# A change to a kernel

A Trainium2 kernel in raw Bass. Each change is traced through the code before it is run; then its result is given, and at the end why.

## The inputs

From the reference program:

~~~python
D_MODEL = 1024
BATCH = 1
SEQ = 512
DEPTH = 1
DEC_BATCH = 1
DEC_SEQ = 1024
PAST_LEN = 128
MIX_DIM = D_MODEL
POOL_WINDOWS = (2, 4, 8, 16)
N_POOL_GROUPS = len(POOL_WINDOWS)
POOL_DIM = MIX_DIM // 2
POOL_GROUP_DIM = POOL_DIM // N_POOL_GROUPS
N_HEADS = 8
QK_NOPE_DIM = 64
QK_ROPE_DIM = 32
V_HEAD_DIM = 64
ATTN_DIM = N_HEADS * V_HEAD_DIM
Q_LORA_RANK = 384
KV_LORA_RANK = 256
ROPE_THETA = 10000.0
Q_BLOCK = 128
IN_PROJ_DIM = POOL_DIM + Q_LORA_RANK + KV_LORA_RANK + QK_ROPE_DIM
N_EXPERTS = 16
CAPACITY_FACTOR = 2
FFN_HIDDEN = 512
LN_EPS = 1e-5
RMS_EPS = 1e-6
DEEPNORM_ALPHA = (2.0 * DEPTH) ** 0.25
DEEPNORM_BETA = (8.0 * DEPTH) ** -0.25
kernel_name = "hybrid_pool_mla_expert_choice_encoder"
_drawn_inputs = setup_inputs
def setup_inputs(seed: int = 0) -> dict:
    key = jax.random.key(seed)
    ks = jax.random.split(key, 24)
    f32 = jnp.float32
    L = DEPTH
    def nrm(k, shape, scale):
        return jax.random.normal(k, shape, f32) * scale
    return {
        "x_prompt": jax.random.normal(ks[0], (BATCH, SEQ, D_MODEL), f32),
        "x_sample": jax.random.normal(ks[1], (DEC_BATCH, DEC_SEQ, D_MODEL), f32),
        "ln_in_g": 1.0 + nrm(ks[2], (D_MODEL,), 0.02),
        "ln_in_b": nrm(ks[3], (D_MODEL,), 0.02),
        "w_in": nrm(ks[4], (L, D_MODEL, IN_PROJ_DIM), D_MODEL ** -0.5),
        "w_pool": nrm(ks[5], (L, N_POOL_GROUPS, POOL_GROUP_DIM, POOL_GROUP_DIM), POOL_GROUP_DIM ** -0.5),
        "pool_scale": 1.0 + nrm(ks[6], (L, POOL_DIM), 0.1),
        "q_norm_g": 1.0 + nrm(ks[7], (L, Q_LORA_RANK), 0.02),
        "w_uq": nrm(ks[8], (L, Q_LORA_RANK, N_HEADS * (QK_NOPE_DIM + QK_ROPE_DIM)), Q_LORA_RANK ** -0.5),
        "kv_norm_g": 1.0 + nrm(ks[9], (L, KV_LORA_RANK), 0.02),
        "w_ukv": nrm(ks[10], (L, KV_LORA_RANK, N_HEADS * (QK_NOPE_DIM + V_HEAD_DIM)), KV_LORA_RANK ** -0.5),
        "w_o": nrm(ks[11], (L, MIX_DIM, D_MODEL), MIX_DIM ** -0.5 * DEEPNORM_BETA),
        "ln1_g": 1.0 + nrm(ks[12], (L, D_MODEL), 0.02),
        "ln1_b": nrm(ks[13], (L, D_MODEL), 0.02),
        "w_router": nrm(ks[14], (L, D_MODEL, N_EXPERTS), D_MODEL ** -0.5),
        "w_gate": nrm(ks[15], (L, N_EXPERTS, D_MODEL, FFN_HIDDEN), D_MODEL ** -0.5),
        "w_up": nrm(ks[16], (L, N_EXPERTS, D_MODEL, FFN_HIDDEN), D_MODEL ** -0.5),
        "w_down": nrm(ks[17], (L, N_EXPERTS, FFN_HIDDEN, D_MODEL), FFN_HIDDEN ** -0.5 * DEEPNORM_BETA),
        "ln2_g": 1.0 + nrm(ks[18], (L, D_MODEL), 0.02),
        "ln2_b": nrm(ks[19], (L, D_MODEL), 0.02),
    }
def setup_inputs(seed=0):
    import zlib
    import numpy as np
    out = dict(_drawn_inputs(seed))
    spreads = {}
    factors = {'ln_in_b': 2.879,
     'q_norm_g': 8.0,
     'kv_norm_g': 8.0,
     'ln2_g': 24.351,
     'ln2_b': 23.88,
     'pool_scale': 4.472,
     'ln1_g': 2.677,
     'ln1_b': 3.73}
    for name, (base, spread) in spreads.items():
        noise = np.random.default_rng([zlib.crc32(name.encode()), seed]).standard_normal(out[name].shape)
        drawn = base * np.exp(spread * noise) if base else spread * noise
        out[name] = __import__('jax').numpy.asarray(drawn.astype(out[name].dtype))
    for name, factor in factors.items():
        out[name] = (out[name] * factor).astype(out[name].dtype)
    return out
~~~

## The kernel

This version passes the check below. Parts that the changes do not touch are left out, as marked.

~~~python
from contextlib import ExitStack
import concourse.bass as bass
from concourse import mybir
import numpy as np
F32, F32R, U32, I32 = mybir.dt.float32, mybir.dt.float32r, mybir.dt.uint32, mybir.dt.int32
ALU, ACT, AX = mybir.AluOpType, mybir.ActivationFunctionType, mybir.AxisListType
P = 128
D = 1024
S_SAMPLE, S_PROMPT = 1024, 512
T = S_SAMPLE + S_PROMPT
N_TILES = T // P
SAMPLE_TILES = S_SAMPLE // P
POOL_WINDOWS = (2, 4, 8, 16)
POOL_DIM, GROUP = 512, 128
N_HEADS, NOPE, ROPE, V_DIM = 8, 64, 32, 64
QK = NOPE + ROPE
Q_RANK, KV_RANK = 384, 256
# ... lines 18 to 24 left out
QT_, KVT_ = Q_RANK // P, KV_RANK // P
# ... lines 26 to 28 left out
    def sb(self, name, shape, dt=F32):
        return self.ctx.enter_context(self.nc.sbuf_tensor(name, shape, dt))
    def ps(self, name, shape=(P, 512)):
        return self.ctx.enter_context(self.nc.psum_tensor(name, list(shape), F32))
    def sem(self, name):
        self.sems.append(self.ctx.enter_context(self.nc.semaphore(name)))
        return self.sems[-1]
# ... lines 36 to 53 left out
def phase_project(nc, ident, dram):
    with ExitStack() as ctx:
        m = Scope(nc, ctx)
        x_in = m.sb("x_in", [P, 2, D])
        x0 = m.sb("x0", [P, 2, D])
# ... lines 59 to 77 left out
        qT, kvT = m.sb("qT", [P, QT_, 2 * P]), m.sb("kvT", [P, KVT_, 2 * P])
        kvT_hi, kvT_lo = m.sb("kvT_hi", [P, 2, KVT_, P], F32R), m.sb("kvT_lo", [P, 2, KVT_, P], F32R)
        krT = m.sb("krT", [P, 2 * P])
        uT = m.sb("uT", [P, 4, 2 * P])
# ... lines 82 to 104 left out
        N_BLOCKS = N_TILES // 2
        PAIRS = N_BLOCKS // 2
# ... lines 107 to 111 left out
        def _(sp):
# ... lines 113 to 139 left out
            def step(i, rows_of_tile, last=False):
                for b in range(2):
# ... lines 142 to 149 left out
                    cols = bass.ds(j * 2 * P, 2 * P)
# ... lines 151 to 262 left out
        def _(dve):
# ... lines 264 to 289 left out
            def scale_latents(j, s, position):
# ... lines 291 to 302 left out
                half = ROPE // 2
                both = k_rope[:, s, :].rearrange("p (d c) -> p d c", d=2)
# ... lines 305 to 438 left out
def phase_attention(nc, ident, dram):
    with ExitStack() as ctx:
        m = Scope(nc, ctx)
        BLK = 512
        PAIRS, BLOCKS, UNITS = N_HEADS // 2, 6, 12
        steps = [(b, [t]) if b % 3 < 2 else (b, [2 * t, 2 * t + 1])
                 for b in range(BLOCKS) for t in range(4 if b % 3 < 2 else 2)]
        STEPS, HALVES = len(steps), 2 * len(steps)
        first_step = [[b for b, _ in steps].index(b) for b in range(BLOCKS)]
        unit_of = [2 * b + tiles[0] // 2 for b, tiles in steps]
        last_step = [max(n for n in range(STEPS) if unit_of[n] == u) for u in range(UNITS)]
        V_STEP = 2
        def is_prompt(n):
            return steps[n][0] % 3 == 2
# ... lines 453 to 460 stand in the diff
        qn_hi, qn_lo = m.sb("qn_hi", [P, QT_, T], F32R), m.sb("qn_lo", [P, QT_, T], F32R)
        kvn_hi, kvn_lo = m.sb("kvn_hi", [P, KVT_, T], F32R), m.sb("kvn_lo", [P, KVT_, T], F32R)
        k_hi, k_lo = m.sb("k_hi", [P, 2, T], F32R), m.sb("k_lo", [P, 2, T], F32R)
        q_hi, q_lo = m.sb("q_hi", [P, 2, BLK], F32R), m.sb("q_lo", [P, 2, BLK], F32R)
        q_table, q_work, q_moved = m.sb("q_table", [P, S_SAMPLE]), m.sb("q_work", [P, BLK]), m.sb("q_moved", [ROPE, BLK])
        v_parts = m.sb("v_hi_lo", [P, N_TILES, 2, 2, V_DIM], F32R)
        v_raw = m.sb("v_raw", [P, N_TILES, 2, V_DIM])
        probs = m.sb("probs", [P, 2, S_SAMPLE])
# ... lines 469 to 480 stand in the diff
        u_in, sum_a, sum_b = m.sb("u_in", [P, W_MAX]), m.sb("window_a", [P, W_MAX]), m.sb("window_b", [P, W_MAX])
        inv_count = m.sb("inv_count", [P, S_SAMPLE])
        ps_s = [m.ps(f"ps_scores{s}", (P, 1024)) for s in range(2)]
        ps_t = [m.ps(f"ps_probsT{s}") for s in range(2)]
        ps_k = [ps_s[0][:, 0:BLK], ps_s[0][:, BLK:2 * BLK], ps_s[1][:, 0:BLK]]
        ps_q, ps_o = m.ps("ps_q"), m.ps("ps_o")
# ... lines 487 to 493 left out
        k_done, k_hi_done, k_lo_done = m.sem("b_k_done"), m.sem("b_k_hi_done"), m.sem("b_k_lo_done")
        q_done, q_rotated, q_shifted = m.sem("b_q_done"), m.sem("b_q_rotated"), m.sem("b_q_shifted")
# ... lines 496 to 503 stand in the diff
        PIECE = T // 2
        piece_raw = m.sb("piece_raw", [P, RING - 2, PIECE])
        pieces = [("kvT", kvn_hi, kvn_lo, k, c) for k in range(KVT_) for c in range(2)] \
            + [("krT", k_hi, k_lo, None, c) for c in range(2)] \
            + [("qT", qn_hi, qn_lo, k, c) for c in range(2) for k in range(QT_)]
# ... lines 509 to 512 left out
        def piece_views(n, part):
            _, hi, lo, k, c = pieces[n]
            buf = hi if part == "hi" else lo
            cols = slice(c * PIECE, (c + 1) * PIECE)
# ... lines 517 to 525 left out
        def _(sp):
# ... lines 527 to 529 left out
            def load_v(v_column):
                sp.dma_start(v_raw[:, :, :, :].rearrange("p t h v -> p t (h v)"), v_rows[:, :, bass.ds(v_column, 2 * V_DIM)]).then_inc(v_loaded, 16)
            def load_weights(q_column, head):
                sp.dma_start(wq_raw[:, :, :, :].rearrange("p t h c -> p t (h c)"),
                             w_q[:, :, bass.ds(q_column, 2 * QK)]).then_inc(wq_loaded, 16)
                for k in range(KVT_):
                    sp.dma_start(wk_raw[:, k, :, :], w_k[k][:, bass.ds(head, 2), 0:NOPE]).then_inc(wk_loaded, 16)
            load_weights(0, 0)
            for n, (name, _, _, k, c) in enumerate(pieces):
                if n >= RING:
                    sp.wait_ge(lat_lo_done, splits_before[n - RING + 1])
                cols = slice(c * PIECE, (c + 1) * PIECE)
                rows, n_rows = (slice(k * P, (k + 1) * P), P) if k is not None else (slice(0, 2 * ROPE), 2 * ROPE)
                sp.dma_start(raw_piece(n, n_rows), dram[name][rows, cols]).then_inc(lat_loaded[n % RING], 16)
# ... lines 544 to 546 left out
            def step(i, last=False):
                if not last:
                    at = [sp.snap((i + 1) * 2 * size) for size in (QK, 1, V_DIM)]
                    sp.wait_ge(v_lo_done, i + 1)
                    sp.wait_ge(w_lo_done, 2 * i + 2)
                    load_weights(*at[0:2])
                    load_v(at[2])
                for b in range(BLOCKS):
# ... lines 555 to 567 stand in the diff
            steps, loads = 1, 0
            pool.wait_ge(table_loaded, 16)
            for start, n in ((0, S_SAMPLE), (S_SAMPLE, S_PROMPT)):
                width = n + 2 * PAD
                if start:
                    pool.wait_ge(window_step, steps)
                    pool.memset(u_in[:, PAD + n:width], 0.0).then_inc(window_step, 1)
                    steps += 1
                for g, window in enumerate(POOL_WINDOWS):
                    pool.wait_ge(window_step, steps)
                    pool.wait_ge(d_stored, 16 * loads)
                    pool.dma_start(u_in[:, PAD:PAD + n], dram["uT"][g * GROUP:(g + 1) * GROUP, start:start + n]).then_inc(u_loaded, 16)
                    pool.dma_start(inv_count[:, 0:n], dram["inv_count"][g, start:start + n].partition_broadcast(P)).then_inc(count_loaded, 16)
# ... lines 581 to 584 left out
                    pool.tensor_tensor(dst[:, 1:width], u_in[:, 0:width - 1], u_in[:, 1:width], ALU.add).then_inc(window_step, 1)
                    steps += 1
                    reach, size = 1, 2
                    while size < window:
                        src, dst, other = dst, other, dst
                        half = size // 2
                        lo, hi = reach + half, width - (reach - 1) - half
                        pool.wait_ge(window_step, steps)
                        pool.tensor_tensor(dst[:, lo:hi], src[:, lo - half:hi - half], src[:, lo + half:hi + half], ALU.add).then_inc(window_step, 1)
# ... lines 594 to 596 left out
                    pool.wait_ge(window_step, steps)
                    pool.tensor_tensor(dst[:, body], dst[:, body], inv_count[:, 0:n], ALU.mult).then_inc(window_step, 1)
                    pool.wait_ge(window_step, steps + 1)
                    pool.tensor_tensor(dst[:, body], dst[:, body], u_in[:, body], ALU.subtract).then_inc(window_step, 1)
                    steps += 2
                    pool.wait_ge(window_step, steps)
                    pool.dma_start(dram["dT"][g * GROUP:(g + 1) * GROUP, start:start + n], dst[:, body]).then_inc(d_stored, 16)
            pool.wait_ge(d_stored, 16 * loads)
        @block.scalar
        def _(act):
            def round_weights(i):
                act.wait_ge(wk_loaded, 32 * (i + 1))
                act.wait_ge(k_done, 3 * i)
                act.activation(wk_hi[:, :, :], wk_raw[:, :, :, :].rearrange("p t h c -> p t (h c)"), ACT.Copy).then_inc(w_hi_done, 1)
                act.wait_ge(wq_widened, 4 * (i + 1))
                act.wait_ge(q_done, BLOCKS * i)
                act.activation(wq_hi[:, :, :, :], wq_wide[:, :, :, :], ACT.Copy).then_inc(w_hi_done, 1)
            round_weights(0)
            def round_pieces(first, after):
                for n in range(first, after):
                    act.wait_ge(lat_loaded[n % RING], 16 * (n // RING + 1))
                    for out, src, _ in piece_views(n, "hi"):
                        act.activation(out, src, ACT.Copy).then_inc(lat_hi_done, 1)
            def shift_rope(i, b):
                act.wait_ge(q_rotated, BLOCKS * i + b + 1)
                act.wait_ge(q_added, BLOCKS * i + b)
                act.activation(q_moved[:, :], q_work[ROPE:2 * ROPE, :], ACT.Copy).then_inc(q_shifted, 1)
            def round_q(i, b):
                act.wait_ge(q_added, BLOCKS * i + b + 1)
                if b != 0 or not isinstance(i, int) or i > 0:
                    act.wait_ge(s_done, STEPS * i + (first_step[b - 1] if b else first_step[-1] - STEPS))
                act.activation(q_hi[:, b % 2, :], q_work[:, :], ACT.Copy).then_inc(q_hi_done, 1)
            def round_probsT(i, n):
                unit = unit_of[n]
                for h in range(2):
                    act.wait_ge(o_done, UNITS * i + max(unit - 1, 0))
                    act.wait_ge(t_done, HALVES * i + 2 * n + h + 1)
                    act.activation(pT_hi[unit % 2][half_place(n, h)], ps_t[h][:, :].rearrange("p (k t) -> p k t", t=P),
                                   ACT.Copy).then_inc(t_hi_done, 1)
            def exponent(i, n):
                tiles = steps[n][1]
                act.wait_ge(t_done, HALVES * i + 2 * max(n - 1, 0))
                act.wait_ge(max_done, STEPS * i + n + 1)
                width = 2 * BLK // len(tiles)
                for x, t in enumerate(tiles):
                    last = act.activation(probs[:, n % 2, x * width:(x + 1) * width], ps_s[n % 2][:, x * width:(x + 1) * width],
                                          ACT.Exp, bias=neg_max[:, n % 2, x:x + 1], accum_out=row_sum[:, t:t + 1])
                last.then_inc(exp_done, 1)
            def copy_low(i, unit):
                act.wait_ge(o_done, UNITS * i + unit + 1)
                act.wait_ge(o_added, UNITS * i + unit)
                act.activation(o_low[:, :], ps_o[V_DIM:P, 0:2 * P], ACT.Copy).then_inc(o_low_copied, 1)
            def round_keys(i, blocks=range(3)):
                for blk in blocks:
                    act.wait_ge(k_done, 3 * i + blk + 1)
                    for head in range(2):
                        act.activation(k_hi[NOPE:P, head, blk * BLK:(blk + 1) * BLK],
                                       ps_k[blk][head * NOPE:(head + 1) * NOPE, :], ACT.Copy).then_inc(k_hi_done, 1)
            def round_v(i):
                act.wait_ge(v_loaded, 16 * (i + 1))
                act.wait_ge(o_done, UNITS * i)
                act.activation(v_parts[:, :, :, 0, :], v_raw[:, :, :, :], ACT.Copy).then_inc(v_hi_done, 1)
            def step(i, last=False):
                for n in range(STEPS):
                    for unit in finished_at(n):
                        copy_low(i, unit)
# ... lines 663 to 694 left out
        def _(dve):
            def widen_weights(i):
                dve.wait_ge(wq_loaded, 16 * (i + 1))
                dve.wait_ge(w_lo_done, 2 * i)
                half = ROPE // 2
# ... lines 700 to 715 left out
            def rotate(i, b):
                blk = b % 3
# ... lines 718 to 720 left out
                nc.vector.tensor_tensor(q_work[:, :], ps_q[:, :], q_table[:, position:position + BLK], ALU.mult).then_inc(q_rotated, 1)
            def add_rope(i, b):
                dve.wait_ge(q_shifted, BLOCKS * i + b + 1)
                nc.vector.tensor_tensor(q_work[0:ROPE, :], q_work[0:ROPE, :], q_moved[:, :], ALU.add).then_inc(q_added, 1)
# ... lines 725 to 727 left out
            def maximum(i, n):
                count = len(steps[n][1])
                dve.wait_ge(exp_done, STEPS * i + max(n - 1, 0))
                dve.wait_ge(s_done, STEPS * i + n + 1)
                nc.vector.tensor_reduce(neg_max[:, n % 2, 0:count], ps_s[n % 2][:, :].rearrange("p (x c) -> p x c", x=count),
                                        op=ALU.max, axis=AX.X, negate=True).then_inc(max_done, 1)
# ... lines 734 to 740 stand in the diff
                    nc.vector.tensor_tensor(pT_lo[unit % 2][at], ps_t[h][:, :].rearrange("p (k t) -> p k t", t=P),
                                            f32(pT_hi[unit % 2][at]), ALU.subtract).then_inc(t_lo_done, 1)
# ... lines 743 to 753 stand in the diff
                        dve.wait_ge(k_hi_done, 6 * i + 2 * blk + 2)
                        keep = (slice(NOPE, P), head, slice(blk * BLK, (blk + 1) * BLK))
                        nc.vector.tensor_tensor(k_lo[keep], ps_k[blk][head * NOPE:(head + 1) * NOPE, :], f32(k_hi[keep]),
# ... lines 757 to 802 left out
        def _(pe):
            def key_block(i, blk):
                if blk == 0:
                    pe.wait_ge(w_lo_done, 2 * i + 2)
                for k in range(KVT_):
                    cols = slice(blk * BLK, (blk + 1) * BLK)
# ... lines 809 to 811 left out
            def query_block(i, b):
                head, blk = b // 3, b % 3
# ... lines 814 to 817 left out
                for k in range(QT_):
                    cols = slice(blk * BLK, (blk + 1) * BLK)
# ... lines 820 to 822 left out
            def scores(i, n):
                b, tiles = steps[n]
# ... lines 825 to 827 left out
                pe.wait_ge(exp_done, STEPS * i + max(n - 1, 0))
                for x in range(2):
                    t, key = (tiles[x], S_SAMPLE) if is_prompt(n) else (tiles[0], x * BLK)
                    rows, cols = slice(t * P, (t + 1) * P), slice(key, key + BLK)
# ... lines 832 to 834 left out
            def transpose_probs(i, n):
                for h in range(2):
                    pe.wait_ge(exp_done, STEPS * i + n + 1)
                    pe.wait_ge(t_lo_done, HALVES * i + max(2 * n + h - 1, 0))
                    for k in range(4):
                        last = nc.tensor.transpose(ps_t[h][:, k * P:(k + 1) * P],
                                                   probs[:, n % 2, (4 * h + k) * P:(4 * h + k + 1) * P], ident[:, :])
                    last.then_inc(t_done, 1)
            def outputs(i, unit, part=0):
                head = unit // 6
                start, nk = (S_SAMPLE, S_PROMPT // P) if is_prompt(last_step[unit]) else (0, S_SAMPLE // P)
# ... lines 846 to 865 stand in the diff
            pe.wait_ge(lat_lo_done, splits_before[FIRST_QUERY_PIECES])
            query_block(0, 0)
            def step(i, last=False):
                for n in range(STEPS):
# ... lines 870 to 875 left out
                    if ahead and n == first_step[steps[n][0]]:
# ... lines 877 to 890 left out
class ExpertWeights:
    CHUNK, HALF, N_CHUNKS = 2048, FFN // 2, 6
# ... lines 893 to 895 left out
        self.dram = dram
# ... lines 897 to 901 left out
    def load(self, sp, e, c):
# ... lines 903 to 906 left out
        else:
            w = self.dram["w_gate" if c in self.GATE else "w_up"]
            cols = slice(c // 2 * self.HALF, (c // 2 + 1) * self.HALF)
            src = w[bass.ds(e, 1), :, cols].rearrange("e (k p) f -> p (e k) f", p=P)
            dst = self.raw[:, c, :].rearrange("p (k f) -> p k f", f=self.HALF)
        sp.dma_start(dst, src).then_inc(self.loaded[c], 16)
def phase_mix(nc, ident, dram, route, experts):
    with ExitStack() as ctx:
        m = Scope(nc, ctx)
        w_raw = experts.raw[:, :, :].rearrange("p c (h d) -> p (c h) d", d=D)
        w_hi = [experts.hi[k // 2][:, k % 2 * D:(k % 2 + 1) * D] for k in range(KD)]
# ... lines 918 to 924 stand in the diff
        stats, moments, rstd = m.sb("ln1_stats", [P, 2, 2, 6]), m.sb("ln1_moments", [P, 2, 2]), m.sb("ln1_rstd", [P, 2])
        half_neg, eps, carrier = m.sb("c_minus_half", [P, 1]), m.sb("c_eps", [P, 1]), m.sb("c_wait_carrier", [P, 1])
        x1T = m.sb("x1T", [P, KD, P])
# ... lines 928 to 930 left out
        SAMPLE_ROWS, PROMPT_ROWS, ROWS = slice(0, N_EXPERTS), slice(32, 32 + N_EXPERTS), 32 + N_EXPERTS
# ... lines 932 to 935 left out
        ps_mix = [m.ps(f"ps_mix{s}", (P, D)) for s in range(2)]
# ... lines 937 to 939 left out
        wp_scaled = m.sem("c_wp_scaled")
        d_loaded = [m.sem(f"c_d_loaded{s}") for s in range(2)]
        pool_done = m.sem("c_pool_done")
# ... lines 943 to 948 stand in the diff
        wo_done, summed, stats_part, stats_done = m.sem("c_wo_done"), m.sem("c_summed"), m.sem("c_stats_part"), m.sem("c_stats_done")
        eps_added, rstd_done, centred, scaled, x1_done = (m.sem("c_" + x) for x in ("eps_added", "rstd_done", "centred", "scaled", "x1_done"))
        acc_done = m.sem("c_acc_done")
# ... lines 952 to 963 left out
        def steps(eng, step):
# ... lines 965 to 969 left out
            for s in range(N_TILES - 2, N_TILES + 2):
                step(s)
        def has(s, lag):
            return not isinstance(s, int) or lag <= s < N_TILES + lag
        def rows_of(t):
            return PROMPT_ROWS if isinstance(t, int) and t >= SAMPLE_TILES else SAMPLE_ROWS
        @block.sync
        def _(sp):
            def load_mix(s, slot):
                cols = bass.ds(s * P, P)
# ... lines 980 to 985 stand in the diff
            sp.dma_start(pool_scale[:, :, :].rearrange("p g d -> p (g d)"),
                         dram["pool_scale"].partition_broadcast(P)).then_inc(consts_loaded, 16)
            load_mix(0, 0)
# ... lines 989 to 993 left out
            sp.dma_start(ln_g[:, :], dram["ln1_g"].partition_broadcast(P)).then_inc(ln_loaded, 16)
            sp.dma_start(ln_b[:, :], dram["ln1_b"].partition_broadcast(P)).then_inc(ln_loaded, 16)
            sp.dma_start(w_router[:, :, :], dram["w_router"].rearrange("(k p) e -> p k e", p=P)).then_inc(ln_loaded, 16)
            load_x0(1, 1)
            def step(s, slot=None):
# ... lines 999 to 1010 left out
                if has(s, 1):
                    t = s - 1
                    sp.wait_ge(x1_done, s)
                    sp.dma_start(dram["x1"][bass.ds(t * P, P), :], x1[:, 1 - slot, :]).then_inc(x1_stored[1 - slot], 16)
                    sp.wait_ge(acc_done, s)
                    sp.dma_start(dram["acc"][bass.ds(t * P, P), :], acc[:, 1 - slot, :]).then_inc(acc_stored[1 - slot], 16)
            steps(sp, step)
            for s in range(2):
                sp.wait_ge(x1_stored[s], 16 * N_TILES // 2)
                sp.wait_ge(acc_stored[s], 16 * N_TILES // 2)
        @block.gpsimd
        def _(pool):
# ... lines 1023 to 1030 left out
            def step(s, slot=None):
# ... lines 1032 to 1035 left out
                pool.tensor_tensor(rstd[:, slot:slot + 1], moments[:, slot, 1:2], eps[:, :], ALU.add).then_inc(eps_added, 1)
# ... lines 1037 to 1039 left out
                pool.tensor_tensor(x1[:, slot, :], x1[:, slot, :], ln_b[:, :], ALU.add).then_inc(x1_done, 1)
            steps(pool, step)
            for c in range(experts.EARLY):
                pool.wait_ge(experts.hi_done, c + 1)
                pool.tensor_tensor(experts.lo[c][:, :], experts.raw[:, c, :], f32(experts.hi[c][:, :]), ALU.subtract).then_inc(experts.lo_done, 1)
# ... lines 1045 to 1051 stand in the diff
            def round_pool(s, slot):
                act.wait_ge(pool_done, s + 1)
                act.activation(mix_hi[:, slot, 0:4, :], ps_t[0][:, :].rearrange("p (k t) -> p k t", t=P), ACT.Copy).then_inc(pool_hi_done, 1)
            round_attention(0, 0)
            for n, k in enumerate(K_ORDER):
                act.wait_ge(w_loaded[n], 16)
                act.activation(w_hi[k], w_raw[:, n, :], ACT.Copy).then_inc(w_hi_done, 1)
                if n == 1:
                    round_pool(0, 0)
            def step(s, slot=None):
                slot = s % 2 if slot is None else slot
                if has(s, 2):
                    act.wait_ge(logits_done, s - 1)
                    act.activation(logitsT[:, :], ps_r[0:N_EXPERTS, 0:P], ACT.Copy).then_inc(logits_copied, 1)
# ... lines 1066 to 1068 left out
                if has(s, 1):
                    if not isinstance(s, int) or s >= 3:
                        act.wait_ge(acc_stored[1 - slot], 16 * ((s - 1) // 2) if isinstance(s, int) else 8 * (s - 1 - (1 - slot)))
                    act.wait_ge(x1_done, s)
                    act.activation(acc[:, 1 - slot, :], x1[:, 1 - slot, :], ACT.Copy, scale=ALPHA).then_inc(acc_done, 1)
# ... lines 1074 to 1077 left out
                if has(s, 1):
                    for h in range(2):
# ... lines 1080 to 1082 left out
                        act.activation(x1T[:, 4 * h:4 * h + 4, :], ps_t[h][:, :].rearrange("p (k t) -> p k t", t=P),
                                       ACT.Copy).then_inc(t_copied, 1)
            steps(act, step)
            act.wait_ge(wo_done, N_TILES)
            for c in range(experts.EARLY):
                act.wait_ge(experts.loaded[c], 16)
# ... lines 1089 to 1094 stand in the diff
                                        ALU.subtract).then_inc(mix_lo_done, 1)
            def rest_pool(s, slot):
                dve.wait_ge(pool_hi_done, s + 1)
                nc.vector.tensor_tensor(mix_lo[:, slot, 0:4, :], ps_t[0][:, :].rearrange("p (k t) -> p k t", t=P),
# ... lines 1099 to 1107 stand in the diff
            dve.wait_ge(ln_loaded, 48)
            dve.wait_ge(filled, 6)
            now, buffer, n_steps = affT, 0, 0
# ... lines 1111 to 1134 left out
            def step(s, slot=None):
# ... lines 1136 to 1144 left out
                if has(s, 2):
                    dve.wait_ge(r_exp_done, s - 1)
                    nc.vector.reciprocal(e_inv[:, :], e_sum[:, :]).then_inc(r_inv_done, 1)
                    dve.wait_ge(r_inv_done, s - 1)
                    dve.wait_ge(aff_turned, s - 2)
                    nc.vector.tensor_scalar(affinity[:, rows_of(s - 2)], e_logits[:, :], e_inv[:, :], None, ALU.mult).then_inc(r_aff_done, 1)
                if has(s, 0):
                    if not isinstance(s, int) or s >= 2:
                        dve.wait_ge(t_done, 2 * (s - 1))
                        dve.wait_ge(acc_done, s - 1)
                        dve.wait_ge(x1_stored[slot], 16 * (s // 2) if isinstance(s, int) else 8 * (s - slot))
                    dve.wait_ge(x0_loaded[slot], 16 * (s // 2 + 1) if isinstance(s, int) else 8 * (s - slot) + 16)
                    dve.wait_ge(wo_done, s + 1)
                    nc.vector.scalar_tensor_tensor(out=x1[:, slot, :], in0=x0[:, slot, :], scalar=ALPHA, in1=ps_mix[slot][:, :],
                                                   op0=ALU.mult, op1=ALU.add).then_inc(summed, 1)
# ... lines 1160 to 1169 left out
                    nc.vector.tensor_scalar(x1[:, slot, :], x1[:, slot, :], moments[:, slot, 0:1], rstd[:, slot:slot + 1],
                                            ALU.subtract, ALU.mult).then_inc(centred, 1)
                    dve.wait_ge(centred, s + 1)
                    nc.vector.tensor_tensor(x1[:, slot, :], x1[:, slot, :], ln_g[:, :], ALU.mult).then_inc(scaled, 1)
                if has(s, 2):
                    dve.wait_ge(aff_turned, s - 1)
                    if rows_of(s - 2) == SAMPLE_ROWS:
                        to = affT[:, bass.ds((s - 2) * P, P)]
                    else:
# ... lines 1179 to 1184 stand in the diff
            both = slice(0, ROWS)
            dve.wait_ge(aff_copied, N_TILES)
            for r in range(JOIN, ROUNDS - 1):
                topk_round(r, both, S_SAMPLE, replace=(both, S_SAMPLE))
            topk_round(ROUNDS - 1, both, S_SAMPLE, replace=(PROMPT_ROWS, S_PROMPT))
            for r in ALONE:
                topk_round(r, PROMPT_ROWS, S_PROMPT, replace=(None, None) if r == ALONE[-1] else (PROMPT_ROWS, S_PROMPT))
            n, found, again = n_steps, slice(FIRST_COLUMN, CAP_SAMPLE), slice(0, CAP_PROMPT)
# ... lines 1193 to 1197 left out
            nc.vector.tensor_scalar(index_f[PROMPT_ROWS, found], index_f[PROMPT_ROWS, found], float(S_SAMPLE), None, ALU.add).then_inc(topk_step, 1)
# ... lines 1199 to 1206 left out
        def _(pe):
            def pool_product(s, slot):
                pe.wait_ge(d_loaded[slot], 16 * ((s - slot) // 2 + 1) if isinstance(s, int) else 8 * (s - slot) + 16)
# ... lines 1210 to 1212 left out
            def output_slices(s, slot, order):
                for n in order:
# ... lines 1215 to 1217 left out
                    for h in range(2):
                        cols = slice(h * 512, (h + 1) * 512)
# ... lines 1220 to 1224 left out
            def step(s, slot=None):
# ... lines 1226 to 1247 left out
                if has(s, 2):
                    nc.tensor.transpose(ps_a[:, 0:N_EXPERTS], logitsT[:, :], ident[0:N_EXPERTS, 0:N_EXPERTS]).then_inc(logits_turned, 1)
# ... lines 1250 to 1264 left out
                if has(s, 2):
                    pe.wait_ge(r_aff_done, s - 1)
                    rows = slice(0, rows_of(s - 2).stop)
                    nc.tensor.transpose(ps_a[rows, P:2 * P], affinity[:, rows], ident[:, :]).then_inc(aff_turned, 1)
# ... lines 1269 to 1273 left out
class OutputNorm:
# ... lines 1275 to 1277 left out
        self.nc, self.dram = nc, dram
# ... lines 1279 to 1289 left out
    def load(self, sp, i, b):
        sp.dma_start(self.a[b], self.dram["acc"][bass.ds((self.SLOTS * i + b) * P, P), :]).then_inc(self.loaded[b], 16)
    def load_constants(self, sp):
        sp.dma_start(self.ln_g, self.dram["ln2_g"].partition_broadcast(P)).then_inc(self.g_loaded, 16)
        sp.dma_start(self.ln_b, self.dram["ln2_b"].partition_broadcast(P)).then_inc(self.b_loaded, 16)
    def load_and_store(self, sp):
        def step(i, dst, first_row, last=False):
# ... lines 1297 to 1318 left out
        def step(i, last=False):
# ... lines 1320 to 1331 left out
    def centre(self, act):
        with act.Fori(0, self.TURNS) as i:
            for b in range(self.SLOTS):
                t = self.SLOTS * i + b
                at = slice(b, b + 1)
# ... lines 1337 to 1354 left out
        def step(i, last=False):
# ... lines 1356 to 1368 left out
def phase_experts(nc, ident, dram, route, experts):
    with ExitStack() as ctx:
# ... lines 1371 to 1374 left out
        CHUNK, HALF, N_CHUNKS = experts.CHUNK, experts.HALF, experts.N_CHUNKS
# ... lines 1376 to 1533 left out
        def _(dve):
# ... lines 1535 to 1551 left out
            def step(e, last=False):
                for f in range(FT):
# ... lines 1554 to 1562 left out
                    nc.vector.tensor_tensor(u[:, f % 2, :], ps_u[:, 0:N], u2[:, f % 2, :], ALU.add).then_inc(u_added, 1)
                    dve.wait_ge(silu_done, 4 * e + f + 1)
                    dve.wait_ge(u_added, 4 * e + f + 1)
                    nc.vector.tensor_tensor(h[:, f % 2, :], sg[:, f % 2, :], u[:, f % 2, :], ALU.mult).then_inc(h_done, 1)
# ... lines 1567 to 1574 left out
                nc.vector.scalar_tensor_tensor(out=y_p[:, :], in0=ps_yp[0:CP, :], scalar=gate_now[1][0:CP, :], in1=y_p_rest[:, :],
                                               op0=ALU.mult, op1=ALU.add).then_inc(yp_scaled, 1)
# ... lines 1577 to 1581 left out
        def _(pe):
# ... lines 1583 to 1593 left out
            def gate_or_up(ps, chunk, f, done):
                for k in range(KD):
                    at = slice(k * HALF + f % 2 * P, k * HALF + (f % 2 + 1) * P)
# ... lines 1597 to 1612 left out
            def down(e, last_expert=False):
                pe.wait_ge(ys_scaled, e)
                hi = slice(0, CS)
                for f in range(FT):
# ... lines 1617 to 1619 left out
                    for half in range(2):
                        cols = slice(half * 512, (half + 1) * 512)
# ... lines 1622 to 1627 left out
                for f in range(FT):
                    for half in range(2):
                        cols = slice(half * 512, (half + 1) * 512)
# ... lines 1631 to 1644 left out
def constants():
    inv = (1.0 / (np.float32(10000.0) ** (np.arange(0, ROPE, 2, dtype=np.float32) / np.float32(ROPE)))).astype(np.float32)
# ... lines 1647 to 1662 left out
INPUTS = {
    "x_sample": (S_SAMPLE, D), "x_prompt": (S_PROMPT, D), "ln_in_g": (D,), "ln_in_b": (D,),
    "w_in": (D, IN_DIM), "w_pool": (4, GROUP, GROUP), "pool_scale": (POOL_DIM,), "q_norm_g": (Q_RANK,),
    "w_uq": (Q_RANK, N_HEADS * QK), "kv_norm_g": (KV_RANK,), "w_ukv": (KV_RANK, N_HEADS * (NOPE + V_DIM)),
    "w_o": (D, D), "ln1_g": (D,), "ln1_b": (D,), "w_router": (D, N_EXPERTS),
    "w_gate": (N_EXPERTS, D, FFN), "w_up": (N_EXPERTS, D, FFN), "w_down": (N_EXPERTS, FFN, D),
# ... lines 1669 to 1675 stand in the diff
    dram = {}
    for name, shape in INPUTS.items():
        dram[name] = nc.dram_tensor("in_" + name, shape, F32, kind="ExternalInput").ap()
    for name, a in constants().items():
        dram[name] = nc.dram_tensor("in_" + name, a.shape, F32, kind="ExternalInput").ap()
    for name, shape in SCRATCH.items():
        dram[name] = nc.dram_tensor("scratch_" + name, shape, F32).ap()
    dram["y_prompt"] = nc.dram_tensor("y_prompt", (S_PROMPT, D), F32, kind="ExternalOutput").ap()
    dram["y_sample"] = nc.dram_tensor("y_sample", (S_SAMPLE, D), F32, kind="ExternalOutput").ap()
    with ExitStack() as ctx:
        m = Scope(nc, ctx)
        ident = m.sb("ident", [P, P])
        ident_zero = m.sem("ident_zero")
        with nc.Block() as block:
            @block.gpsimd
            def _(pool):
                pool.memset(ident[:, :], 0.0).then_inc(ident_zero, 1)
# ... lines 1693 to 1716 left out
~~~

## The check

Each version is built for the chip and then run in the instruction-level simulator with its race detector on. The run must end, and the outputs must be finite and agree with the reference within bounds. A version can fail by a data race, a semaphore race, a deadlock, NaN or inf, wrong values, a read of memory that it has not written, or a refusal by the build. The simulator fills memory that was never written with NaN and refuses most reads of bytes that still belong to an earlier tile.

## Change 1, to the kernel above

~~~diff
--- before.py
+++ after.py
@@ -453,8 +453,13 @@
         SPLIT = (0, 1, 2, 6, 7, 8)
         def output_parts(n):
             return [(u, part) for u in range(UNITS) for part in range(2 if u in SPLIT else 1) if last_step[u] + 2 + part == n]
+        def o_cols(unit):
+            return slice(unit % 2 * 2 * P, (unit % 2 + 1) * 2 * P)
         def finished_at(n):
             return [u for u in range(UNITS) if last_step[u] + (4 if u in SPLIT else 3) == n]
+        def tile_of(n):
+            b, tiles = steps[n]
+            return slice(b % 3 * 4 + tiles[0], b % 3 * 4 + tiles[-1] + 1)
         def half_place(n, h):
             k, x = (0, h) if is_prompt(n) else (4 * h, steps[n][1][0] % 2)
             return slice(None), slice(k, k + 4), slice(x * P, (x + 1) * P)
@@ -469,12 +474,12 @@
         pT_hi = [m.sb(f"pT_hi{s}", [P, 8, 2 * P], F32R) for s in range(2)]
         pT_lo = [m.sb(f"pT_lo{s}", [P, 8, 2 * P], F32R) for s in range(2)]
         neg_max = m.sb("neg_max", [P, 2, 2])
-        row_sum, inv_sum = m.sb("row_sum", [P, 4]), m.sb("inv_sum", [P, 4])
+        row_sum, inv_sum = m.sb("row_sum", [P, 4]), m.sb("inv_sum", [P, 2, N_TILES])
         wq_raw, wq_wide = m.sb("wq_raw", [P, QT_, 2, QK]), m.sb("wq_wide", [P, QT_, 2, P])
         wq_hi, wq_lo = m.sb("wq_hi", [P, QT_, 2, P], F32R), m.sb("wq_lo", [P, QT_, 2, P], F32R)
         wk_raw = m.sb("wk_raw", [P, KVT_, 2, NOPE])
         wk_hi, wk_lo = m.sb("wk_hi", [P, KVT_, P], F32R), m.sb("wk_lo", [P, KVT_, P], F32R)
-        o_low, o_sum = m.sb("o_low", [V_DIM, 2 * P]), m.sb("o_sum", [V_DIM, 2 * P])
+        o_low = m.sb("o_low", [V_DIM, 2 * P])
         o_out = m.sb("o_out", [V_DIM, 2, BLK])
         PAD = max(POOL_WINDOWS) // 2
         W_MAX = S_SAMPLE + 2 * PAD
@@ -496,8 +501,9 @@
         q_added, q_hi_done, q_lo_done = m.sem("b_q_added"), m.sem("b_q_hi_done"), m.sem("b_q_lo_done")
         s_done, max_done, exp_done = m.sem("b_s_done"), m.sem("b_max_done"), m.sem("b_exp_done")
         t_done, t_hi_done, t_lo_done = m.sem("b_t_done"), m.sem("b_t_hi_done"), m.sem("b_t_lo_done")
-        o_done, inv_done, o_low_copied, o_added, o_scaled = (
-            m.sem("b_" + x) for x in ("o_done", "inv_done", "o_low_copied", "o_added", "o_scaled"))
+        o_done, inv_done, o_low_copied, o_added = (
+            m.sem("b_" + x) for x in ("o_done", "inv_done", "o_low_copied", "o_added"))
+        inv_stored = [m.sem(f"b_inv_stored{h}") for h in range(2)]
         o_stored = [m.sem(f"b_o_stored{s}") for s in range(2)]
         u_loaded, count_loaded = m.sem("b_u_loaded"), m.sem("b_count_loaded")
         window_step, d_stored = m.sem("b_window_step"), m.sem("b_d_stored")
@@ -555,13 +561,19 @@
                     head, blk = b // 3, b % 3
                     first = POOL_DIM + (2 * i + head) * V_DIM
                     rows = bass.ds(first if last else sp.snap(first), V_DIM)
-                    sp.wait_ge(o_scaled, UNITS * i + 2 * b + 2)
+                    sp.wait_ge(o_added, UNITS * i + 2 * b + 2)
                     sp.dma_start(dram["mixT"][rows, blk * BLK:(blk + 1) * BLK], o_out[:, b % 2, :]).then_inc(o_stored[b % 2], 16)
+                    if blk == 2:
+                        sp.wait_ge(inv_done, STEPS * i + last_step[2 * b + 1] + 1)
+                        of_head = dram["inv"][bass.ds(2 * i + head if last else sp.snap(2 * i + head), 1), :]
+                        with nc.allow_non_contiguous_dma("a float per row, once a head"):
+                            sp.dma_start(of_head.rearrange("h (t p) -> p (h t)", p=P), inv_sum[:, head, :]).then_inc(inv_stored[head], 16)
             with sp.Fori(0, PAIRS - 1) as i:
                 step(i)
             step(PAIRS - 1, last=True)
             for s in range(2):
                 sp.wait_ge(o_stored[s], 16 * 3 * PAIRS)
+                sp.wait_ge(inv_stored[s], 16 * PAIRS)
         @block.gpsimd
         def _(pool):
             pool.memset(u_in[:, :], 0.0).then_inc(window_step, 1)
@@ -734,7 +746,9 @@
             def rest_probsT(i, n):
                 unit, tiles = unit_of[n], slice(steps[n][1][0], steps[n][1][-1] + 1)
                 dve.wait_ge(exp_done, STEPS * i + n + 1)
-                nc.vector.reciprocal(inv_sum[:, tiles], row_sum[:, tiles]).then_inc(inv_done, 1)
+                if n in (0, first_step[3]):
+                    dve.wait_ge(inv_stored[n > 0], 16 * i)
+                nc.vector.reciprocal(inv_sum[:, steps[n][0] // 3, tile_of(n)], row_sum[:, tiles]).then_inc(inv_done, 1)
                 for h in range(2):
                     dve.wait_ge(t_hi_done, HALVES * i + 2 * n + h + 1)
                     at = half_place(n, h)
@@ -743,11 +757,8 @@
             def divide(i, unit):
                 b = unit // 2
                 dve.wait_ge(o_low_copied, UNITS * i + unit + 1)
-                nc.vector.tensor_tensor(o_sum[:, :], ps_o[0:V_DIM, 0:2 * P], o_low[:, :], ALU.add).then_inc(o_added, 1)
                 dve.wait_ge(o_stored[b % 2], 16 * (3 * i + b // 2))
-                dve.wait_ge(o_added, UNITS * i + unit + 1)
-                nc.vector.tensor_tensor(o_out[:, b % 2, (unit % 2) * 2 * P:(unit % 2 + 1) * 2 * P], o_sum[:, :],
-                                        ps_o[0:V_DIM, 2 * P:4 * P], ALU.mult).then_inc(o_scaled, 1)
+                nc.vector.tensor_tensor(o_out[:, b % 2, o_cols(unit)], ps_o[0:V_DIM, 0:2 * P], o_low[:, :], ALU.add).then_inc(o_added, 1)
             def rest_keys(i, blocks=range(3)):
                 for blk in blocks:
                     for head in range(2):
@@ -846,20 +857,14 @@
                 if unit == 0:
                     pe.wait_ge(v_lo_done, i + 1)
                 pe.wait_ge(t_lo_done, HALVES * i + 2 * last_step[unit] + 2)
-                pe.wait_ge(o_scaled, UNITS * i + unit)
+                pe.wait_ge(o_added, UNITS * i + unit)
                 parts = 2 if unit in SPLIT else 1
                 for k in range(part * nk // parts, (part + 1) * nk // parts):
                     both = v_parts[:, start // P + k, head, :, :].rearrange("p a v -> p (a v)")
                     nc.tensor.matmul(ps_o[:, 0:2 * P], both, pT_hi[unit % 2][:, k, :], start=k == 0, stop=False)
-                    nc.tensor.matmul(ps_o[:, 0:2 * P], both, pT_lo[unit % 2][:, k, :], start=False, stop=k == nk - 1)
-                if part < parts - 1:
-                    return
-                pe.wait_ge(inv_done, STEPS * i + last_step[unit] + 1)
-                for x in range(2):
-                    at = unit % 2 * 2 + x
-                    last = nc.tensor.matmul(ps_o[0:V_DIM, (2 + x) * P:(3 + x) * P], inv_sum[:, at:at + 1].to_broadcast([P, V_DIM]),
-                                            ident[:, :], start=True, stop=True)
-                last.then_inc(o_done, 1)
+                    last = nc.tensor.matmul(ps_o[:, 0:2 * P], both, pT_lo[unit % 2][:, k, :], start=False, stop=k == nk - 1)
+                if part == parts - 1:
+                    last.then_inc(o_done, 1)
             pe.wait_ge(lat_lo_done, splits_before[2 * KVT_])
             for blk in range(3):
                 key_block(0, blk)
@@ -918,7 +923,7 @@
         w_lo = [experts.lo[k // 2][:, k % 2 * D:(k % 2 + 1) * D] for k in range(KD)]
         w_pool, pool_scale = m.sb("w_pool", [P, 4, P]), m.sb("pool_scale_all", [P, 4, P])
         d = m.sb("d", [P, 2, 4, P])
-        mix_raw = m.sb("mix_raw", [P, 2, 4, P])
+        mix_raw, inv_rows = m.sb("mix_raw", [P, 2, 4, P]), m.sb("inv_rows", [P, 2, 4, P])
         mix_hi, mix_lo = m.sb("mix_hi", [P, 2, KD, P], F32R), m.sb("mix_lo", [P, 2, KD, P], F32R)
         x0, x1, acc = m.sb("x0_again", [P, 2, D]), m.sb("x1", [P, 2, D]), m.sb("acc_out", [P, 2, D])
         ln_g, ln_b = m.sb("ln1_g_all", [P, D]), m.sb("ln1_b_all", [P, D])
@@ -943,6 +948,7 @@
         w_loaded = [m.sem(f"c_w_loaded{k}") for k in range(KD)]
         w_hi_done, w_lo_done = m.sem("c_w_hi_done"), m.sem("c_w_lo_done")
         mix_loaded = [m.sem(f"c_mix_loaded{s}") for s in range(2)]
+        inv_loaded, mix_scaled = [m.sem(f"c_inv_loaded{s}") for s in range(2)], m.sem("c_mix_scaled")
         mix_hi_done, mix_lo_done = m.sem("c_mix_hi_done"), m.sem("c_mix_lo_done")
         pool_hi_done, pool_lo_done = m.sem("c_pool_hi_done"), m.sem("c_pool_lo_done")
         x0_loaded = [m.sem(f"c_x0_loaded{s}") for s in range(2)]
@@ -980,6 +986,10 @@
                 by_slice = lambda name: dram[name].rearrange("(k p) t -> p k t", p=P)
                 sp.dma_start(d[:, slot, :, :], by_slice("dT")[:, :, cols]).then_inc(d_loaded[slot], 16)
                 sp.dma_start(mix_raw[:, slot, :, :], by_slice("mixT")[:, 4:8, cols]).then_inc(mix_loaded[slot], 16)
+                for half in range(2):
+                    of_heads = dram["inv"].rearrange("(k h) t -> h k t", h=2)[half, :, cols]
+                    sp.dma_start(inv_rows[half * V_DIM:(half + 1) * V_DIM, slot, :, :],
+                                 of_heads.partition_broadcast(V_DIM)).then_inc(inv_loaded[slot], 16)
             def load_x0(s, slot):
                 sp.dma_start(x0[:, slot, :], dram["x0"][bass.ds(s * P, P), :]).then_inc(x0_loaded[slot], 16)
             sp.dma_start(w_pool[:, :, :], dram["w_pool"].rearrange("g c d -> c g d")).then_inc(consts_loaded, 16)
@@ -1045,7 +1055,7 @@
         @block.scalar
         def _(act):
             def round_attention(s, slot):
-                act.wait_ge(mix_loaded[slot], 16 * ((s - slot) // 2 + 1) if isinstance(s, int) else 8 * (s - slot) + 16)
+                act.wait_ge(mix_scaled, s + 1)
                 if not isinstance(s, int) or s >= 2:
                     act.wait_ge(wo_done, s - 1)
                 act.activation(mix_hi[:, slot, 4:8, :], mix_raw[:, slot, :, :], ACT.Copy).then_inc(mix_hi_done, 1)
@@ -1089,6 +1099,10 @@
                 act.activation(experts.hi[c][:, :], experts.raw[:, c, :], ACT.Copy).then_inc(experts.hi_done, 1)
         @block.vector
         def _(dve):
+            def scale_attention(s, slot):
+                dve.wait_ge(mix_loaded[slot], 16 * ((s - slot) // 2 + 1) if isinstance(s, int) else 8 * (s - slot) + 16)
+                dve.wait_ge(inv_loaded[slot], 32 * ((s - slot) // 2 + 1) if isinstance(s, int) else 16 * (s - slot) + 32)
+                nc.vector.tensor_tensor(mix_raw[:, slot, :, :], mix_raw[:, slot, :, :], inv_rows[:, slot, :, :], ALU.mult).then_inc(mix_scaled, 1)
             def rest_attention(s, slot):
                 dve.wait_ge(mix_hi_done, s + 1)
                 nc.vector.tensor_tensor(mix_lo[:, slot, 4:8, :], mix_raw[:, slot, :, :], f32(mix_hi[:, slot, 4:8, :]),
@@ -1099,9 +1113,12 @@
                                         f32(mix_hi[:, slot, 0:4, :]), ALU.subtract).then_inc(pool_lo_done, 1)
             dve.wait_ge(consts_loaded, 32)
             nc.vector.tensor_tensor(w_pool[:, :, :], w_pool[:, :, :], pool_scale[:, :, :], ALU.mult).then_inc(wp_scaled, 1)
+            scale_attention(0, 0)
             rest_attention(0, 0)
             for n, k in enumerate(K_ORDER):
                 dve.wait_ge(w_hi_done, n + 1)
+                if n == 4:
+                    scale_attention(1, 1)
                 nc.vector.tensor_tensor(w_lo[k], w_raw[:, n, :], f32(w_hi[k]), ALU.subtract).then_inc(w_lo_done, 1)
                 if n == 1:
                     rest_pool(0, 0)
@@ -1179,6 +1196,8 @@
                         at = (s - 2 - SAMPLE_TILES) * P
                         to = left[(JOIN - 1) % 2][PROMPT_ROWS, at:at + P]
                     nc.vector.tensor_copy(to, ps_a[rows_of(s - 2), P:2 * P]).then_inc(aff_copied, 1)
+                if not isinstance(s, int) or s + 2 < N_TILES:
+                    scale_attention(s + 2, slot)
                 early_topk(s, 1)
             steps(dve, step)
             assert next(sample_rounds, None) is None
@@ -1669,7 +1688,7 @@
     "ln2_g": (D,), "ln2_b": (D,),
 }
 SCRATCH = {
-    "x0": (T, D), "uT": (POOL_DIM, T), "qT": (Q_RANK, T), "kvT": (KV_RANK, T), "krT": (P, T), "v": (T, 512), "dT": (POOL_DIM, T),
+    "x0": (T, D), "uT": (POOL_DIM, T), "qT": (Q_RANK, T), "kvT": (KV_RANK, T), "krT": (P, T), "v": (T, 512), "inv": (N_HEADS, T), "dT": (POOL_DIM, T),
     "mixT": (D, T), "x1": (T, D), "acc": (T, D),
 }
 def build(nc, phases="ABCD"):
~~~

### Trace

1. Hunks in order.
   - Helpers `o_cols(unit)` and `tile_of(n)`.
   - `inv_sum` grows from [P,4] to [P,2,N_TILES]; `o_sum` goes.
   - Semaphore `o_scaled` goes; `inv_stored[0..1]` arrive.
   - SP stores `o_out` on `o_added`, and once a head stores `inv_sum[:, head, :]` to `dram["inv"]`; final waits are added.
   - The DVE reciprocal gets a new target and an `inv_stored` wait.
   - `divide` becomes one add into `o_out`.
   - PE `outputs` loses the broadcast matmuls into `ps_o[.., 2P:4P]` and the `inv_done` wait; `o_done` moves to the last product.
   - Mix: `inv_rows`, `inv_loaded[2]`, `mix_scaled`; two broadcast loads per tile.
   - `round_attention` waits on `mix_scaled`; DVE gains `scale_attention` at three call places.
   - Scratch `inv` is (8, T).

2. Indices of `inv_sum`. Blocks 0 to 5 have 4, 4, 2, 4, 4, 2 steps, so STEPS = 20 and `first_step[3]` = 10. For n=0, `tile_of` is 0:1; for n=7 (b=1, t=3) it is 7:8; for n=8 (tiles 0,1) it is 8:10; for n=9 it is 10:12. The head index `steps[n][0] // 3` is 0 for n<10 and 1 afterwards. Twelve columns per head are each written once, and widths match `row_sum[:, tiles]` (1 or 2).

3. Is `inv_sum` complete at its store? At b=2, SP waits `STEPS * i + last_step[5] + 1` = 20i+10, which is n = 0..9. At b=5 it is 20i+20. `inv_done` rises once per n from DVE alone, so each count names one prefix. Complete.

4. Could the next pair overwrite `inv_sum` under the store? At n=0 DVE waits `inv_stored[0]` ≥ 16i, and at n=10 `inv_stored[1]` ≥ 16i; later reciprocals follow on the FIFO queue. Each semaphore gets one 16 per pair, and the next store needs reciprocals behind that wait, so two stores never share one semaphore in flight. The Trainium skill's warning about two DMAs filling one count does not apply.

5. Can those waits hang? For i=1, n=0, SP must have passed b=2 of pair 0, needing `o_added` ≥ 6. Unit 5 ends at n=9 and is finished at n=12 of pair 0, well before. For n=10 of pair 1, SP needs `o_added` ≥ 12. Unit 11 ends at n=19 and its nominal finish is n=22, past the end of the step; the lines that handle the spill are left out, but whether drained there or at n=2 of pair 1, it precedes n=10. At i=0 and i=3 the waits are 0 and 48, met by three earlier stores. The final waits, 16·4 each, equal four stores.

6. The single add. `nc.vector.tensor_tensor(o_out[:, b % 2, o_cols(unit)], ps_o[0:V_DIM, 0:2 * P], o_low[:, :], ALU.add)` has one PSUM input and one SBUF input, fp32, both starting at partition 0, width 256. Its `o_low_copied` wait follows `o_done`. The `o_stored` wait now stands before the only writer of `o_out`. `o_added` rises once per unit.

7. Who relied on `o_scaled`? PE waits `o_added` ≥ 12i+unit before reusing `ps_o`; by then the add has read rows 0..63 and, before it, `copy_low` has read rows 64..127. `copy_low` itself waits `o_added` before rewriting `o_low`. SP waits 12i+2b+2, both units of the block. All readers are covered.

8. The removed `inv_done` wait on PE. `outputs` still waits `t_lo_done` ≥ 2·last_step+2, which DVE raises after the reciprocal of the same n, so nothing else lost an edge through it. The WAR on `row_sum` (n=9 rewrites tiles of n=6,7) rests on the DVE placement of `maximum`, partly unseen, and this diff does not alter those waits.

9. Split units. Part 0 of unit 0 runs k=0..3 with `start` at k=0 and no increment; part 1 runs k=4..7, whose last product carries `o_done`. For unsplit units `part == parts - 1` holds at once. One increment per unit. No broadcast matmul now clears bits in the bank, and the next unit begins with `start=True`.

10. The DRAM layout. The store writes `inv[2i+head, t*P+p]` from `inv_sum[p, head, t]`; mix column blk*512 + t*128 + p is tile blk*4+t, as `tile_of` numbers it. The view `h (t p) -> p (h t)` has h=1 and gives [128, 12], like the existing `p (e k) f` view. The destination is strided by element, hence 1536 four-byte runs, 96 per engine, far below the 65,535 limit.

11. Loads in mix. `(k h) t -> h k t` with h=2 selects head 2k+half. Attention rows are POOL_DIM + (2·pair+head)·64, so slice 4+k, partitions half·64 on, is exactly that head. Source after broadcast is [64,4,128], as is the destination. Both halves are loaded, so all 128 partitions are written. Phase B waited for its stores before ending.

12. `inv_loaded` counts. Each tile adds 32. For s=0, 1 the wait is 32; for s=10 it is 192; the symbolic form 16(s−slot)+32 gives 64 at s=2. Full counts only, so no partial landing passes.

13. Order of scaling. Calls are 0 in the prologue, 1 at n=4, then s+2 at the end of `step(s)`: tile 11 at s=9, and none at s=10. So `mix_scaled` ≥ s+1 means tiles 0..s. ACT reads `mix_raw` after it, and `rest_attention` reads after `mix_hi_done`, which also orders the DVE-to-DVE read. The in-place product has two SBUF inputs both at partition 0.

14. Could `scale_attention` hang DVE? The prologue needs `load_mix(0, 0)`, printed early. Tile 1 at n=4 needs `load_mix(1, 1)`, which lies among unseen lines 989 to 993 or 999 to 1010; `load_x0(1, 1)` in the prologue suits a prologue load of tile 1. The load of s+2 must wait for the old readers of `mix_raw`; the last is the DVE residue of tile s, from before this point in `step(s)`. No printed cycle appears.

15. Can a new `inv_rows` load overwrite tile s early? Its only reader, scaling of s, precedes ACT rounding and the residue of s, the last reader of `mix_raw[slot]`. SP's wait lines are left out, but any wait that frees `mix_raw` frees `inv_rows` too.

16. Space. Attention: +80 B −1024 B for `o_sum`. Mix: +4096 B per partition; sizes of `experts.hi` and `experts.lo` are left out, so the total cannot be formed. Semaphores grow by one and by three.

17. Weighing. No printed line yields a race, a wrong index or an unmet count. The riskiest access is the reuse of `inv_sum` across pairs, closed by `dve.wait_ge(inv_stored[n > 0], 16 * i)`. The remaining risk is the mix phase's space and the unseen load order. The forecast is a pass.

Verdict before the run: it passes the check (chance of passing: 84 in 100).

### Result

The version passed the check. It also gave the right result on a Trainium2 chip.

## Why change 1 passed

A near version failed with a data race:

~~~text
PsumBankConflict: PSUM bank conflict (core 0): Activation READ(ps_o) and the earlier PE WRITE(ps_o) both use PSUM bank 7, partitions 64-95, and nothing orders them: the earlier instruction is PE instruction #1535 and engine Activation is only synchronized with PE instructions through #1515.
Prior Instruction I-4272 :  PE Matmult out=[dt.float32@ps_o_set+256:[[512, 128], [1, 256]]] in=[dt.float32r@pT_lo1_set+512:[[2048, 128], [1, 256]], dt.float32r@v_hi_lo_set+512:[[3072, 128], [1, 128]]] start_tensor_calc=False stop_tensor_calc=False tile_size=(128, 128) tile_position=(0, 0) 
[cut]
~~~

From that version to this one:

~~~diff
--- before.py
+++ after.py
@@ -658,5 +658,5 @@
                 act.wait_ge(o_done, UNITS * i + unit + 1)
                 act.wait_ge(o_added, UNITS * i + unit)
-                act.activation(o_low[:, :], ps_o[V_DIM:P, o_cols(unit)], ACT.Copy).then_inc(o_low_copied, 1)
+                act.activation(o_low[:, :], ps_o[V_DIM:P, 0:2 * P], ACT.Copy).then_inc(o_low_copied, 1)
             def round_keys(i, blocks=range(3)):
                 for blk in blocks:
@@ -759,5 +759,5 @@
                 dve.wait_ge(o_low_copied, UNITS * i + unit + 1)
                 dve.wait_ge(o_stored[b % 2], 16 * (3 * i + b // 2))
-                nc.vector.tensor_tensor(o_out[:, b % 2, o_cols(unit)], ps_o[0:V_DIM, o_cols(unit)], o_low[:, :], ALU.add).then_inc(o_added, 1)
+                nc.vector.tensor_tensor(o_out[:, b % 2, o_cols(unit)], ps_o[0:V_DIM, 0:2 * P], o_low[:, :], ALU.add).then_inc(o_added, 1)
             def rest_keys(i, blocks=range(3)):
                 for blk in blocks:
@@ -858,10 +858,10 @@
                     pe.wait_ge(v_lo_done, i + 1)
                 pe.wait_ge(t_lo_done, HALVES * i + 2 * last_step[unit] + 2)
-                pe.wait_ge(o_added, UNITS * i + max(unit - 1, 0))
+                pe.wait_ge(o_added, UNITS * i + unit)
                 parts = 2 if unit in SPLIT else 1
                 for k in range(part * nk // parts, (part + 1) * nk // parts):
                     both = v_parts[:, start // P + k, head, :, :].rearrange("p a v -> p (a v)")
-                    nc.tensor.matmul(ps_o[:, o_cols(unit)], both, pT_hi[unit % 2][:, k, :], start=k == 0, stop=False)
-                    last = nc.tensor.matmul(ps_o[:, o_cols(unit)], both, pT_lo[unit % 2][:, k, :], start=False, stop=k == nk - 1)
+                    nc.tensor.matmul(ps_o[:, 0:2 * P], both, pT_hi[unit % 2][:, k, :], start=k == 0, stop=False)
+                    last = nc.tensor.matmul(ps_o[:, 0:2 * P], both, pT_lo[unit % 2][:, k, :], start=False, stop=k == nk - 1)
                 if part == parts - 1:
                     last.then_inc(o_done, 1)
~~~

The easiest place to break is the handover of `ps_o` from one unit to the next. PE may start unit u+1 only when ACT has read rows 64 to 127 of unit u and DVE rows 0 to 63. `pe.wait_ge(o_added, UNITS * i + unit)` keeps it right: the add that raises `o_added` waits for `o_low_copied`, so the count covers both reads. Before the change `o_scaled` did this.

The near version gave odd units columns 256 to 511 and waited only for `max(unit - 1, 0)`, so one unit could run ahead. The message's PE write is at `ps_o_set+256` with `pT_lo1`, an odd unit at k=2, head 0. The other side is an Activation read of `ps_o`, in bank 7, partitions 64-95, with Activation synchronized with PE only through #1515. The operands of that read are cut off. The only Activation read of `ps_o` in the printed lines is `copy_low`. The units are likely 0 (read) and 1 (part 0 written), both placed at n=5; units 2 and 3, both placed at n=9, fit the printed operands too.

The deciding rule, in the message and the Trainium skill's PSUM page, is that two engines may not use one bank and 32-partition quadrant at once, even at disjoint columns. Halving the columns therefore separates nothing. The skill says such a collision raises an error on the chip; no chip run of the near version is shown.

The trace in hindsight. The forecast was right. Step 7 decided it: PE's wait on `o_added` covers the reads by both ACT and DVE before `ps_o` is reused. Step 17 instead named the reuse of `inv_sum` as the riskiest access; that too is closed by its printed wait. Steps 5, 8, 14, 15 and 16 leaned partly on left-out lines: the spilled units, the place of `maximum`, the load of tile 1, SP's waits before reloading `mix_raw`, and the mix phase's space. The passing build settles the space, and the simulator pass settles the deadlock and race doubts for the simulator.

To carry over. When a change rewrites which semaphore frees a PSUM accumulator, check that PE's wait covers every other engine's read of that bank and quadrant. Moving the next unit to other columns of the same bank does not replace that wait.
